# Two layers mixing SSD, attention and gated recurrence, with a feed-forward part

A Trainium2 kernel in Tile, and a series of changes to it. Each change is traced through the code, then its result is given.

The kernel keeps most activations feature-major as [128, 512] tiles and multiplies them with weights streamed from DRAM. Most weights and activations are split into a float32r high part and a low part, and fm, tm and tm_wide sum three products (hi·hi, hi·lo, lo·hi) per K step in a PSUM bank. The first layer runs a convolution with SSD over four chunks and a gated attention; the second runs a compressed and sparse attention with the hgrn recurrence, and a feed-forward part follows. DMA loads, ACT rounds most high parts and evaluates exponentials, DVE and POOL do elementwise work, and PE does the matmuls. Tags with fixed slot counts hold the tiles, and the scheduler derives semaphores and slot waits from the reads and writes.

## The inputs

The reference program's inputs, by name, type and shape:

~~~text
x: float32 [1, 512, 1024]
norm_pre: float32 [1, 1024]
w_in: float32 [1, 1024, 8720]
b_gate: float32 [1, 2048]
conv_w: float32 [1, 4, 1536]
conv_b: float32 [1, 1536]
dt_bias: float32 [1, 16]
a_log: float32 [1, 16]
d_skip: float32 [1, 16]
ssd_norm: float32 [1, 1024]
w_ssd_proj: float32 [1, 1024, 1024]
w_sb_proj: float32 [1, 1024, 1024]
w_out: float32 [1, 1024, 1024]
norm_post: float32 [1, 1024]
norm_mix_2: float32 [1, 1024]
w_in_2: float32 [1, 1024, 3352]
q_norm_2: float32 [1, 64]
k_norm_2: float32 [1, 3, 64]
cmp_pos_k_2: float32 [1, 32, 64]
cmp_pos_v_2: float32 [1, 32, 64]
cmp_k_w1_2: float32 [1, 2048, 128]
cmp_k_w2_2: float32 [1, 128, 64]
cmp_v_w1_2: float32 [1, 2048, 128]
cmp_v_w2_2: float32 [1, 128, 64]
hgrn_lb_logits_2: float32 [2, 512]
hgrn_o_norm_2: float32 [1, 128]
w_out_2: float32 [1, 1024, 1024]
norm_ffn_2: float32 [1, 1024]
w_gate_up_2: float32 [1, 1024, 5632]
w_down_2: float32 [1, 2816, 1024]
~~~

## The kernel

This version passes the check below. Parts that the changes do not touch are left out, as marked.

~~~python
import math
from contextlib import ExitStack, contextmanager
import numpy as np
import concourse.bass as bass
import concourse.tile as tile
from concourse import mybir
from concourse._compat import with_exitstack
F32 = mybir.dt.float32
F32R = mybir.dt.float32r
BF = mybir.dt.bfloat16
U8 = mybir.dt.uint8
AF = mybir.ActivationFunctionType
OP = mybir.AluOpType
AX = mybir.AxisListType
T = 512
D = 1024
KT = 8
EPS = 1e-6
NEG = -1e30
NCMP = 31
DFF = 2816
VEC = {}
# ... lines 23 to 29 left out
NVEC = _n
CST = ("ident", "tri", "strict", "negtri", "ones", "negones", "block", "sbneg", "diagneg",
# ... lines 32 to 61 left out
def fm_chunks(w):
    k, n = w.shape
    return np.ascontiguousarray(w.reshape(k // 128, 128, n // 128, 128).transpose(2, 1, 0, 3))
def tm_chunks(w):
    k, n = w.shape
    a = w.reshape(k // 512, 4, 128, n // 256, 256).transpose(3, 0, 2, 1, 4)
    return np.ascontiguousarray(a.reshape((k // 512) * (n // 256), 128, 4, 256))
def wide(w):
    return np.ascontiguousarray(w.reshape(KT, 128, -1).transpose(1, 0, 2))
def cols(v):
    return np.ascontiguousarray(np.asarray(v).reshape(-1, 128).T)
def prep(inp):
# ... lines 74 to 111 left out
    def put(name, x):
        s, n = VEC[name]
        v[:, s:s + n] = x
# ... lines 115 to 123 left out
    put("q_norm", cols(np.tile(inp["q_norm_2"][0], 2)))
    put("k_norm", np.tile(inp["k_norm_2"][0], (1, 2)).T)
# ... lines 126 to 135 left out
    return a
def bc(ap, n):
    return ap.unsqueeze(len(ap.shape)).to_broadcast(list(ap.shape) + [n])
def bcm(ap, n):
    p, f = ap.shape
    return ap.unsqueeze(1).to_broadcast([p, n, f])
@with_exitstack
def kernel_body(ctx: ExitStack, tc: tile.TileContext, A, out, dump=None):
    nc = tc.nc
    if dump is None:
        def dump(name, t):
            pass
    sb = ctx.enter_context(tc.tile_pool(name="sb", bufs=1))
    b1 = ExitStack()
    pool1 = b1.enter_context(tc.tile_pool(name="b1", bufs=1))
    dpool = ctx.enter_context(tc.tile_pool(name="dram", bufs=1, space=bass.MemoryType.DRAM))
    psum = ctx.enter_context(tc.tile_pool(name="psum", bufs=1, space=bass.MemoryType.PSUM))
    ACT, DVE, PE, POOL = nc.scalar, nc.vector, nc.tensor, nc.gpsimd
    BUFS = {"wr": 2, "wh": 3, "wl": 3, "H": 16, "X": 8, "RS": 1}
    BUFS1 = {"V": 16, "qk": 8, "ph": 6, "t1": 4, "t2": 3, "wt": 2, "to": 1, "sg": 5, "ga": 3, "zb": 2, "A": 8}
    cur = [pool1, BUFS1]
    def tt(tag, shape=(128, T), dt=F32, name=None):
        if tag in BUFS:
            return sb.tile(list(shape), dt, name=name or tag, tag=tag, bufs=BUFS[tag])
        return cur[0].tile(list(shape), dt, name=name or tag, tag=tag, bufs=cur[1][tag])
    def pt(tag, shape=(128, T)):
        bufs = {"d": 2, "l": 3, "o": 1, "s": 2}[tag]
        return psum.tile(list(shape), F32, name="ps_" + tag, tag=tag, bufs=bufs)
    @contextmanager
    def hot():
        with tc.high_priority(offset=100000):
            yield
    def al(tag):
        return lambda nm, sh=(128, T), dt=F32: tt(tag, sh, dt, nm)
    def act(o, i, f, **kw):
        return ACT.activation(o, i, f, **kw)
    def stt(o, a, s, b, op0, op1, eng=None):
        return (eng or DVE).scalar_tensor_tensor(o, a, s, b, op0=op0, op1=op1)
    def ts(o, a, s0, s1, op0, op1=None, eng=None):
        if op1 is None:
            return (eng or DVE).tensor_scalar(o, a, s0, None, op0=op0)
        return (eng or DVE).tensor_scalar(o, a, s0, s1, op0=op0, op1=op1)
    def tens(o, a, b, op, eng=None):
        return (eng or DVE).tensor_tensor(o, a, b, op=op)
    def mm(o, lhsT, rhs, start, stop, **kw):
        PE.matmul(o, lhsT=lhsT, rhs=rhs, start=start, stop=stop, **kw)
    ACT.preload_act_table_set("natural_log_exp_and_others")
    vec = sb.tile([128, NVEC], F32, name="vec")
    nc.sync.dma_start(vec, A["vec"])
    def V(name, i=0, n=1):
        s = VEC[name][0]
        return vec[:, s + i:s + i + n]
    ones = sb.tile([128, 128], F32, name="f_ones")
    POOL.memset(ones, 1.0)
    weng = [DVE]
    def weight(src, n):
        raw = tt("wr", (128, 1024))
        hi = tt("wh", (128, 1024), F32R)
        lo = tt("wl", (128, 1024), F32R)
        nc.sync.dma_start(raw[:, :n], src)
        act(hi[:, :n], raw[:, :n], AF.Copy)
        tens(lo[:, :n], raw[:, :n], hi[:, :n].bitcast(F32), OP.subtract, eng=weng[0])
        return hi, lo
    def split(src, name, alloc, scale=None, cols=T, parts=128, eng=None):
        hi, lo = alloc(name + "h", (128, cols), F32R), alloc(name + "l", (128, cols), F32R)
        h, l = hi[:parts], lo[:parts]
        if scale is None:
            act(h, src, AF.Copy)
            tens(l, src, h.bitcast(F32), OP.subtract, eng=eng)
        else:
            act(h, src, AF.Copy, scale=scale)
            stt(l, src, scale, h.bitcast(F32), OP.mult, OP.subtract)
        return hi, lo
    lo_half, hi_half = slice(0, 64), slice(64, 128)
    own = (lo_half, hi_half)
    other = (hi_half, lo_half)
    def stack_q(src, names, alloc, scale):
        out = []
        for a in range(2):
            t = alloc(f"{names}{a}", dt=F32R)
            act(t[own[a]], src[own[a]], AF.Copy, scale=scale)
            stt(t[other[a]], src[own[a]], scale, t[own[a]].bitcast(F32), OP.mult, OP.subtract)
            out.append(t)
        return out
    def stack_k(src, names, alloc):
        out = [alloc(f"{names}{a}", dt=F32R) for a in range(2)]
        lo = alloc(names + "l", dt=F32R)
        for a in range(2):
            t = out[a]
            act(t[own[a]], src[own[a]], AF.Copy)
            POOL.tensor_copy(t[other[a]], t[own[a]].bitcast(F32))
            tens(lo[own[a]], src[own[a]], t[own[a]].bitcast(F32), OP.subtract)
        return out, lo
    def split_w(x, w, hl):
        act(hl[0], x, AF.Copy, scale=w)
        stt(hl[1], x, w, hl[0].bitcast(F32), OP.mult, OP.subtract)
    def fm(w, m, R, ks=range(KT), tag="d", cols=slice(0, T), W=None):
        ps = pt(tag)[:, :cols.stop - cols.start]
        ks = list(ks)
        nk = len(ks)
        for k0 in range(0, nk, 8):
            n = min(8, nk - k0)
            lo_k = min(ks[k0:k0 + n])
            hi, lo = W or weight(A[w][m, :, lo_k:lo_k + n, :].rearrange("p k c -> p (k c)"), n * 128)
            for j in range(k0, k0 + n):
                k = ks[j]
                s = slice((k - lo_k) * 128, (k - lo_k + 1) * 128)
                mm(ps, hi[:, s], R[k][0][:, cols], j == 0, False)
                mm(ps, hi[:, s], R[k][1][:, cols], False, False)
                mm(ps, lo[:, s], R[k][0][:, cols], False, j == nk - 1)
        return ps
    def tm(w, g, R, tag="d"):
        W = [weight(A[w][2 * g + i].rearrange("p k c -> p (k c)"), 1024) for i in range(2)]
        for t in range(4):
            ps = pt(tag)
            c = slice(t * 128, (t + 1) * 128)
            for k in range(KT):
                hi, lo = W[k // 4]
                s = slice((k % 4) * 256, (k % 4 + 1) * 256)
                mm(ps[:, :256], R[k][0][:, c], hi[:, s], k == 0, False)
                mm(ps[:, :256], R[k][1][:, c], hi[:, s], False, False)
                mm(ps[:, :256], R[k][0][:, c], lo[:, s], False, k == KT - 1)
            yield t, ps[:, :256]
    def tm_wide(w, n, R, tags):
        ps = [pt(t)[:, :n] for t in tags]
        for k0 in range(0, KT, 3):
            k1 = min(KT, k0 + 3)
            W = weight(A[w][:, k0:k1, :].rearrange("p k c -> p (k c)"), (k1 - k0) * n)
# ... lines 264 to 271 left out
    def sigmoid(y, s, tmp=None):
        t = s if tmp is None else tmp
        act(t, y, AF.Abs)
        act(t, t, AF.Exp, scale=-1.0)
        act(t, t, AF.Ln, bias=1.0)
        stt(t, y, 0.0, t, OP.min, OP.subtract)
        act(s, t, AF.Exp)
    def sm_red(pool):
        return pool.tile([128, 8], F32, name="red", tag="red", bufs=4)
    eps = sb.tile([128, 1], F32, name="eps")
    POOL.memset(eps, EPS)
    def rsqrt_of(ps, n, cols=T, out=None):
        r = tt("sg") if out is None else out
        act(r[:, :cols], ps, AF.Ln, scale=1.0 / n, bias=eps)
        act(r[:, :cols], r[:, :cols], AF.Exp, scale=-0.5)
        return r
    def acc_sq(acc, src, first, cols=T):
        if first:
            act(acc, src, AF.Square)
        else:
            s = tt("sg", (128, cols))
            act(s, src, AF.Square)
            tens(acc, acc, s, OP.add)
    def bcast_sum(acc, lhsT=None, cols=T, tag="s"):
        ps = pt(tag)[:, :cols]
        mm(ps, ones if lhsT is None else lhsT, acc, True, True)
        return ps
    dump("mark:start", None)
    vt, at = al("V"), al("A")
    def w_fm(w, m):
        return weight(A[w][m].rearrange("p k c -> p (k c)"), 1024)
    W8 = w_fm("w_xbc", 8)
    weng[0] = POOL
    xT, XW = [], []
    for k in range(KT):
        t = vt(f"x{k}")
        nc.sync.dma_start(t, A["xT"][:, k, :])
        xT.append(t)
        hi = tt("t1" if k < 4 else "t2" if k < 7 else "zb", dt=F32R, name=f"xwh{k}")
        lo = tt("ph" if k < 6 else "qk", dt=F32R, name=f"xwl{k}")
        split_w(t, V("norm_pre", k), (hi, lo))
        XW.append((hi, lo))
        if k == 3:
            W9 = w_fm("w_xbc", 9)
    acc = tt("sg")
    for k in range(KT):
        acc_sq(acc, xT[k], k == 0)
    RS0 = rsqrt_of(bcast_sum(acc), D)
    rsc0 = sb.tile([128, 4], F32, name="rsc0")
    ps = pt("s")[:, :4]
    for t in range(4):
        mm(ps[:, t:t + 1], acc[:, t * 128:(t + 1) * 128], ones[:, 0:1], True, True)
    act(rsc0, ps, AF.Ln, scale=1.0 / D, bias=eps)
    act(rsc0, rsc0, AF.Exp, scale=-0.5)
    xb0 = {}
    def early(j, W=None):
        pf = fm("w_xbc", j, XW, W=W)
        xb0[j] = vt(f"xb{j}")
        tens(xb0[j], pf, RS0, OP.mult)
    early(8, W8)
    early(9, W9)
    V2 = {}
    halves = lambda t: t.rearrange("p (h x d) -> p h x d", x=2, d=64)
    def v_evac(t, g, ps, scale=1.0):
        V2[t, g] = vt(f"v{t}{g}", dt=F32R)
        hi, lo = halves(V2[t, g])[:, :, 0, :], halves(V2[t, g])[:, :, 1, :]
        pv = ps.rearrange("p (h d) -> p h d", d=64)
        act(hi, pv, AF.Copy, scale=scale)
        stt(lo, pv, scale, hi.bitcast(F32), OP.mult, OP.subtract)
    sm = lambda nm, n=64, dt=F32: pool1.tile([128, n], dt, name=nm)
    u, e, w1, m0, lp, dtt = (sm(f"dt_{i}") for i in range(6))
    v3 = lambda t, n=16: t.rearrange("p (c h) -> p c h", h=n)
    for t, ps in enumerate(tm_wide("w_v0", 272, XW, ("l", "l", "l", "o"))):
        stt(v3(u)[:, t, :], ps[:, 256:272], rsc0[:, t:t + 1], V("dt_bias", 0, 16), OP.mult, OP.add)
        v_evac(t, 0, ps[:, :256], rsc0[:, t:t + 1])
    early(10)
    early(11)
    R = []
    with hot():
        for k in range(KT):
            t = tt("sg")
            stt(t, xT[k], V("norm_pre", k), RS0, OP.mult, OP.mult)
            R.append(split(t, f"h{k}", al("H"), eng=POOL if k % 2 else DVE))
    cst0 = [tt("qk", name="cst0") for i in range(3)]
    for i in range(3):
        nc.sync.dma_start(cst0[i], A["cst"][:, i * T:(i + 1) * T])
    def C(name):
        i = CST.index(name)
        return cst0[i // 4][:, (i % 4) * 128:(i % 4 + 1) * 128]
    def Cf(name):
        t = sb.tile([128, 128], F32, name="f_" + name)
        POOL.tensor_copy(t, C(name))
        return t
    def Cr(name):
        t = pool1.tile([128, 128], F32R, name="r_" + name)
        POOL.tensor_copy(t, C(name))
        return t
    def Cb(name):
        t = sb.tile([128, 128], BF, name="b_" + name)
        POOL.tensor_copy(t, C(name))
        return t
    block, ident, tri = Cf("block"), Cf("ident"), Cf("tri")
# ... lines 374 to 382 left out
    tens(w1, w1, m0, OP.add)
    DVE.reciprocal(w1, w1)
    tens(w1, w1, e, OP.mult)
    tens(lp, lp, w1, OP.mult)
    tens(m0, m0, e, OP.mult)
    tens(lp, lp, m0, OP.add)
    stt(dtt, u, 0.0, lp, OP.max, OP.add)
    aneg = sm("aneg", 16)
    act(aneg, V("a_log", 0, 16), AF.Exp)
    adt = sm("adt")
    stt(v3(adt), v3(dtt), -1.0, aneg.unsqueeze(1).to_broadcast([128, 4, 16]), OP.mult, OP.mult)
    adh, adl = sm("adh", 64, F32R), sm("adl", 64, F32R)
    DVE.tensor_copy(adh, adt)
    tens(adl, adt, adh.bitcast(F32), OP.subtract)
    ps = pt("s")
    for i, L in enumerate((strict_r, ones_r)):
# ... lines 399 to 401 left out
    act(dec, ps[:, :128], AF.Exp)
    dte, cdec = v3(dec[:, 0:64]), v3(dec[:, 64:128])
    ps = pt("s")
    for c in range(4):
# ... lines 406 to 408 left out
    act(ecs, ps[:16], AF.Exp)
    ecr = tt("ga", dt=F32R, name="ecr")
    POOL.memset(ecr[:48].bitcast(F32), 0.0)
    DVE.tensor_copy(ecr[:16], ecs)
    tens(ecr[32:48], ecs, ecr[:16].bitcast(F32), OP.subtract)
    selr = []
    for i in range(2):
        t = tt("sg")
        nc.sync.dma_start(t[:48], A["cst"][:48, len(CST) * 128 + i * T:len(CST) * 128 + (i + 1) * T])
        selr.append(tt("zb", dt=F32R))
        DVE.tensor_copy(selr[i][:48], t[:48])
    dump("dtt", dtt); dump("adt", adt); dump("dec", dec)
    dump("mark:xbc", None)
    XBC = [None] * 12
    for j in [8, 9, 10, 11] + list(range(8)):
        y = vt(f"xs{j}") if j < 8 else at(f"bc{j}")
        if j in xb0:
            ps = xb0[j]
        else:
            ps = fm("w_xbc", j, R)
        with hot():
            act(y, ps, AF.Identity, scale=V("conv_w", 4 * j + 3), bias=V("conv_b", j))
            for i in (2, 1, 0):
                n = 3 - i
                stt(y[:, n:], ps[:, :T - n], V("conv_w", 4 * j + i), y[:, n:], OP.mult, OP.add)
        s = tt("sg")
        sigmoid(y, s)
        tens(y, y, s, OP.mult)
        XBC[j] = y
    for j in range(12):
        dump(f"xbc{j}", XBC[j])
    xs, Bm, Cm = XBC[:8], XBC[8:10], XBC[10:12]
    with hot():
        cbT, Btm = [], []
        for g in range(2):
            ps = pt("s")
            for c in range(4):
                s = slice(c * 128, (c + 1) * 128)
                mm(ps[:, s], Bm[g][:, s], Cm[g][:, s], True, True)
            t = at(f"cbT{g}")
            tens(t.rearrange("p (c l) -> p c l", c=4), ps.rearrange("p (c l) -> p c l", c=4), bcm(tri, 4), OP.mult)
            cbT.append(t)
            ps = pt("s")
            for c in range(3):
                s = slice(c * 128, (c + 1) * 128)
                PE.transpose(ps[:, s], Bm[g][:, s], ident)
            t = at(f"btm{g}", (128, 384))
            act(t, ps[:, :384], AF.Copy)
            Btm.append(t)
    dump("mark:z", None)
    M, Z = [], []
    for j in range(8):
        ps = fm("w_z", j, R)
        z = tt("X", name=f"z{j}")
        sigmoid(ps, z)
        tens(z, ps, z, OP.mult)
        Z.append(z)
    with hot():
        dump("mark:ssd", None)
        xdt, S = {}, {}
        for c in range(4):
            for g in range(2):
                ps = pt("l")
                for j in range(4):
                    PE.transpose(ps[:, j * 128:(j + 1) * 128], xs[4 * g + j][:, c * 128:(c + 1) * 128], ident)
                t = tt("qk", name=f"xdt{c}{g}")
                tens(t.rearrange("p (h d) -> p h d", h=8), ps.rearrange("p (h d) -> p h d", h=8),
                     bc(v3(dtt)[:, c, 8 * g:8 * g + 8], 64), OP.mult)
                xdt[c, g] = t
                if c == 3:
                    continue
                xw = tt("sg")
                tens(xw.rearrange("p (h d) -> p h d", h=8), t.rearrange("p (h d) -> p h d", h=8),
                     bc(dte[:, c, 8 * g:8 * g + 8], 64), OP.mult)
                ps = pt("o")
                mm(ps, Btm[g][:, c * 128:(c + 1) * 128], xw, True, True)
                S[c + 1, g] = tt("ph", name=f"S{c + 1}{g}")
                if c == 0:
                    act(S[1, g], ps, AF.Copy)
                else:
                    sn = S[c + 1, g]
                    tens(sn.rearrange("p (h d) -> p h d", h=8), S[c, g].rearrange("p (h d) -> p h d", h=8),
                         bc(cdec[:, c, 8 * g:8 * g + 8], 64), OP.mult)
                    tens(sn, sn, ps, OP.add)
        YN = []
        for g in range(2):
            acc = tt("sg")
            ys = []
            for Q in (2 * g, 2 * g + 1):
                at_c = []
                for c in range(4):
                    sr = []
                    for part in (adh, adl):
                        t = tt("t1", dt=F32R)
                        tens(t.rearrange("p (h l) -> p h l", h=4), bcm(tri, 4),
                             bc(part[:, c * 16 + 4 * Q:c * 16 + 4 * Q + 4].bitcast(F32), 128), OP.mult, eng=POOL)
                        sr.append(t)
                    ps = pt("l")
                    mm(ps, strict_r, sr[0], True, False)
                    mm(ps, strict_r, sr[1], False, True)
                    t = tt("t2")
                    act(t, ps, AF.Exp)
                    tens(t.rearrange("p (h l) -> p h l", h=4), t.rearrange("p (h l) -> p h l", h=4),
                         bcm(cbT[g][:, c * 128:(c + 1) * 128], 4), OP.mult)
                    at_c.append(t)
                for j in (2 * Q, 2 * Q + 1):
                    pd = pt("l")
                    for c in range(4):
                        for hh in range(2):
                            h = 2 * j + hh
                            mm(pd[hh * 64:hh * 64 + 64, c * 128:(c + 1) * 128],
                               xdt[c, g][:, (h % 8) * 64:(h % 8) * 64 + 64],
                               at_c[c][:, (h % 4) * 128:(h % 4 + 1) * 128], True, True)
# ... lines 522 to 524 left out
                           Cm[g][:, c * 128:(c + 1) * 128], True, True)
                    pe = pt("s")
                    mm(pe, selr[j // 4][:48, (j % 4) * 128:(j % 4 + 1) * 128], ecr[:48], True, True)
                    E = tt("wt")
                    act(E[:, 128:], pe[:, 128:], AF.Copy)
                    tens(E[:, 128:], E[:, 128:], po[:, 128:], OP.mult)
                    y = xs[j]
                    stt(y, y, V("d_skip", j), pd, OP.mult, OP.add)
                    tens(y[:, 128:], y[:, 128:], E[:, 128:], OP.add)
                    dump(f"y{j}", y)
                    tens(y, y, Z[j], OP.mult)
                    acc_sq(acc, y, j % 4 == 0)
                    ys.append((j, y))
            r = rsqrt_of(bcast_sum(acc), 512)
            for j, y in ys:
                stt(y, y, V("ssd_norm", j), r, OP.mult, OP.mult)
                YN.append(split(y, f"yn{j}", al("qk") if g == 0 else at))
    def load_v(gs):
        for g in gs:
            for t, ps in tm("w_v", g - 1, R):
                v_evac(t, g, ps)
    dump("mark:vw", None)
    load_v((1,))
    weng[0] = DVE
    for m in range(8):
        ps = fm("w_ssd", m, YN)
        t = tt("X", name=f"m{m}")
        act(t, ps, AF.Copy)
        M.append(t)
    load_v((2, 3))
    dump("mark:sb", None)
    O = []
    OFF = {0: 0, 1: 128, 2: 256, 3: 384}
    for p in range(8):
        ps = fm("w_ga", p, R, tag="s")
        y = tt("sg")
        with hot():
# ... lines 562 to 564 left out
        tens(M[p], M[p], t, OP.mult)
        ps = fm("w_zb", p, R, tag="s")
        y = tt("sg")
        with hot():
            act(y, ps, AF.Copy)
        z = tt("zb")
        sigmoid(y, z)
        tens(z, y, z, OP.mult)
        ps = fm("w_q", p, R)
        with hot():
            q = stack_q(ps, "q", al("qk"), 0.125)
        ps = fm("w_k", p, R)
        with hot():
            k, kl = stack_k(ps, "k", al("qk"))
        with hot():
            for a in range(2):
                h = 2 * p + a
                pp = slice(a * 64, a * 64 + 64)
                loc = {3: (0, 256), 2: (0, 0), 1: (1, 0), 0: (2, 0)}
                banks = [(3, 2), (1,), (0,)]
                width = [384, 384, 512]
                L = []
                for b, kts in enumerate(banks):
                    ps = pt("l")
                    for kt in kts:
                        o = loc[kt][1]
                        n = T - 128 * kt
                        dst = ps[:, o:o + n]
                        ks_ = slice(kt * 128, kt * 128 + 128)
                        qs = slice(kt * 128, T)
                        mm(dst, k[a][:, ks_], q[a][:, qs], kt == kts[0], False, skip_group_check=True)
# ... lines 596 to 600 left out
                for b, kts in enumerate(banks):
# ... lines 602 to 610 left out
                    for kt in kts:
# ... lines 612 to 614 left out
                        for k2 in range(3, kt - 1, -1):
                            x0, x1, xo = sp[k2]
                            w2 = T - 128 * k2
                            LT = negtri_r if k2 == kt else negones_r
# ... lines 619 to 637 left out
    MR = []
# ... lines 639 to 651 left out
    R = [(tt("H", dt=F32R, name=f"gh{m}"), tt("H", dt=F32R, name=f"gl{m}")) for m in range(8)]
    XS = dpool.tile([8, 128, T], F32, name="x1s")
    RS = tt("RS")
    rsc = sb.tile([128, 4], F32, name="rsc")
    HF = T // 2
# ... lines 657 to 691 left out
    pool2 = b2.enter_context(tc.tile_pool(name="b2", bufs=1))
    cur[:] = [pool2, {"q2": 10, "kv": 6, "vv": 2, "hv": 4, "hk": 4, "pt": 6, "P": 2, "PT": 6, "PC": 4, "to": 1, "sg": 5}]
    dump("mark:b2", None)
    sm2 = lambda nm, n=64, dt=F32: pool2.tile([128, n], dt, name=nm)
# ... lines 696 to 701 left out
    LM = lambda i: lmask[:, i * 128:(i + 1) * 128]
# ... lines 703 to 705 left out
    def nrm(w, m, tag="d", W=None):
        ps = fm(w, m, R, tag=tag, W=W)
        t = tt("sg")
        tens(t, ps, RS, OP.mult)
        return t
    def hgrn(h):
# ... lines 712 to 723 left out
        with tc.high_priority(offset=50000):
            U = tt("pt", name="U")
# ... lines 726 to 730 left out
            for c in range(4):
                s = slice(c * 128, (c + 1) * 128)
                mm(ps[:, s], k[:, s], q[:, s], True, True)
            DVE.copy_predicated(A3, bcm(LM(0), 4), ps.rearrange("p (c t) -> p c t", c=4))
            Ax = [tt("X", name="ax0"), tt("X", name="ax1")]
            px = [None, None]
            for lv, m in enumerate((1, 2, 4, 8, 16, 32, 64, 128, 256)):
                F = tt("pt")
# ... lines 739 to 742 left out
                if m > 1:
                    act(ev[:, :, 0, :], Uv[:, :, 0, :], AF.Exp)
                    tens(Fv[:, :, 0, :], kv[:, :, 0, :], ev[:, :, 0, :], OP.mult)
                else:
                    DVE.tensor_copy(Fv[:, :, 0, :], kv[:, :, 0, :])
                tens(Fv[:, :, 1, :], qv[:, :, 1, :], ev[:, :, 1, :], OP.mult)
                if m <= 64:
                    ps = pt("l")
                    for c in range(4):
                        s = slice(c * 128, (c + 1) * 128)
                        mm(ps[:, s], F[:, s], F[:, s], True, True)
                    DVE.copy_predicated(A3, bcm(LM(lv + 1), 4), ps.rearrange("p (c t) -> p c t", c=4))
                elif m == 128:
                    for i in range(2):
                        px[i] = pt("s")
                    mm(px[0][:, 0:128], F[:, 0:128], F[:, 128:256], True, True)
                    mm(px[1][:, 256:384], F[:, 256:384], F[:, 384:512], True, True)
                else:
                    mm(px[0][:, 128:384], F[:, 0:128], F[:, 256:512], True, True)
                    mm(px[1][:, 0:256], F[:, 128:256], F[:, 256:512], True, True)
                if m < 256:
                    tot_u = Pv[:, :, 1, m - 1:m].to_broadcast([128, T // (2 * m), m])
                    tot_p = Pv[:, :, 0, m - 1:m].to_broadcast([128, T // (2 * m), m])
                    tens(Uv[:, :, 0, :], Uv[:, :, 0, :], tot_u, OP.add, eng=POOL)
                    tens(Pv[:, :, 1, :], Pv[:, :, 1, :], tot_p, OP.add, eng=POOL)
            for i in range(2):
                act(Ax[i][:, :384], px[i][:, :384], AF.Copy)
            po = pt("o")
            hs = slice(h * 128, (h + 1) * 128)
            for c in range(4):
                s = slice(c * 128, (c + 1) * 128)
                mm(po[:, s], HV[c][:, hs], Ai[:, s], c == 0, False, skip_group_check=True)
            mm(po[:, 128:], HV[0][:, hs], Ax[0][:, :384], False, False, skip_group_check=True)
            mm(po[:, 256:], HV[1][:, hs], Ax[1][:, :256], False, False, skip_group_check=True)
            mm(po[:, 384:], HV[2][:, hs], Ax[1][:, 256:384], False, True, skip_group_check=True)
            o = tt("sg")
            act(o, po, AF.Square)
            r = rsqrt_of(bcast_sum(o), 128)
            o2 = tt("X", name=f"hm{h}")
            stt(o2, po, V("o_norm"), r, OP.mult, OP.mult)
        return o2
    def head_norm(ps, w, nm):
        o = tt("sg")
        act(o, ps, AF.Square)
        r = rsqrt_of(bcast_sum(o, block), 64, out=o)
        t = ps
        stt(t, ps, w, r, OP.mult, OP.mult)
        dump(nm, t)
        return t
    KC, VC = None, None
    CW = [weight(A["w_kv"][2 + i].rearrange("p k c -> p (k c)"), 1024) for i in range(2)]
    cps = [pt("d") for i in range(2)]
    for c in (slice(0, HF), slice(HF, T)):
        for ps, (hi, lo) in zip(cps, CW):
            for k in range(KT):
                s = slice(k * 128, (k + 1) * 128)
                mm(ps[:, c], hi[:, s], R[k][0][:, c], k == 0, False)
                mm(ps[:, c], hi[:, s], R[k][1][:, c], False, False)
                mm(ps[:, c], lo[:, s], R[k][0][:, c], False, k == KT - 1)
    craw = []
    for ps in cps:
        with hot():
            t = tt("sg")
            tens(t, ps, RS, OP.mult)
            craw.append(t)
    for i, (w1n, pos, w2) in enumerate((("w_c1k", "pos_k", "cw2k"), ("w_c1v", "pos_v", "cw2v"))):
        with hot():
            ps = craw[i]
            stk = cur[0].tile([128, 768], F32, name="stk", tag="stk", bufs=1)
            sv = stk.rearrange("p (g t) -> p g t", g=3)
            POOL.memset(sv[:, 2, :], 0.0)
            POOL.tensor_copy(sv[:, 2, 0:16], V(pos, 0, 16))
            for g in range(2):
                for par in range(2):
                    act(sv[par * 64:par * 64 + 64, g, :], ps[g * 64:g * 64 + 64, par::2], AF.Copy)
            raws = []
            for b in range(4):
                if i == 0:
                    raw = tt("PT", name="w1")
                else:
                    if b % 2 == 0:
                        wt2 = tt("P", (128, 1280), name="w1")
                    raw = wt2[:, (b % 2) * T:(b % 2 + 1) * T]
                nc.sync.dma_start(raw, A[w1n][:, b * 4:(b + 1) * 4, :].rearrange("p k c -> p (k c)"))
                raws.append(raw)
            ph = pt("s")
            for ii in range(16):
                L = raws[ii // 4][:, (ii % 4) * 128:(ii % 4 + 1) * 128]
                mm(ph[:, :93].rearrange("p (g j) -> p g j", g=3), L, sv[:, :, ii:ii + 241:8], ii == 0, ii == 15)
            bias = sm2(f"cb{i}", 1)
            act(bias, ph[:, 62:63], AF.Copy)
            x, y = sm2(f"cx{i}", 62), sm2(f"cy{i}", 62)
            act(x, ph[:, :62], AF.Identity, bias=bias)
            tens(y, x, x, OP.mult)
            ts(y, y, 2 * 0.044715 * math.sqrt(2 / math.pi), 2 * math.sqrt(2 / math.pi), OP.mult, OP.add)
            tens(y, y, x, OP.mult)
            z = sm2(f"cz{i}", 62)
            sigmoid(y, z)
            tens(x, x, z, OP.mult)
            if i == 0:
                w2d = sm2("w2d", 128)
                for b in range(2):
                    DVE.tensor_copy(w2d[:, b * 64:b * 64 + 64], V(w2, 0, 64))
                pk = pt("s")
                mm(pk[:, :62], w2d, x, True, True)
                kc = sm2("kc", 32)
                POOL.memset(kc, 0.0)
                for g in range(2):
                    act(kc[g * 64:g * 64 + 64, :NCMP], pk[g * 64:g * 64 + 64, g * 31:g * 31 + 31], AF.Copy)
                o = sm2("kcs", 32)
                act(o, kc, AF.Square)
                pk = pt("s")
                mm(pk[:, :32], block, o, True, True)
                r = rsqrt_of(pk[:, :32], 64, 32)
                stt(kc, kc, V("k_norm", 0), r[:, :32], OP.mult, OP.mult)
                dump("kcn", kc)
                kz = tt("sg", name="kz")
                POOL.memset(kz, 0.0)
                for j in range(4):
                    DVE.tensor_copy(kz[:, j * 160:j * 160 + 32], kc)
                KC = stack_k(kz, "kcz", al("PT"))
            else:
                VC = []
                for g in range(2):
                    x4 = sm2(f"x4{g}", 128)
                    POOL.memset(x4, 0.0)
                    DVE.tensor_copy(x4.rearrange("p (r j) -> p r j", r=4)[:, :, :31],
                                    x[:, g * 31:g * 31 + 31].unsqueeze(1).to_broadcast([128, 4, 31]))
                    pv = pt("s")
                    mm(pv[:, :64], x4, V(w2, 0, 64), True, True)
                    v = sm2(f"vc{g}", 128, F32R)
                    act(v[:, :64], pv[:, :64], AF.Copy)
                    tens(v[:, 64:], pv[:, :64], v[:, :64].bitcast(F32), OP.subtract)
                    VC.append(v)
    dump("mark:q2", None)
    Q2 = []
    for j in range(4):
        ps = nrm("w_q2", j, "l" if j < 3 else "d")
        Q2.append(stack_q(head_norm(ps, V("q_norm"), f"nq{j}"), f"nq{j}", al("q2"), 0.125))
    KS = []
    for i in range(2):
        ps = nrm("w_kv", i)
        KS.append(stack_k(head_norm(ps, V("k_norm", 1 + i), f"nk{i}"), f"nk{i}", al("kv")))
    VS = [tt("vv", (128, 1024), F32R) for i in range(2)]
    gts = sm2("gts", 96)
    gv = gts.rearrange("p (b h r) -> p b h r", b=4, r=3)
    for t, ps in enumerate(tm_wide("w_vv", 280, R, ("l", "l", "l", "d"))):
        ts(gts[:, t * 24:(t + 1) * 24], ps[:, 256:280], rsc[:, t:t + 1], None, OP.mult)
        for i in range(2):
            v = halves(VS[i][:, t * 256:(t + 1) * 256])
            hi, lo = v[:, :, 0, :], v[:, :, 1, :]
            pv = ps[:, i * 128:(i + 1) * 128].rearrange("p (h d) -> p h d", d=64)
            act(hi, pv, AF.Copy, scale=rsc[:, t:t + 1])
            stt(lo, pv, rsc[:, t:t + 1], hi.bitcast(F32), OP.mult, OP.subtract)
    sigmoid(gts, gts, sm2("gtt", 96))
    with hot():
        dump("mark:cmp", None)
        PC = [(tt("PC", name="pch", dt=F32R), tt("PC", name="pcl", dt=F32R)) for g in range(2)]
# ... lines 901 to 937 left out
    HV = [tt("hv", name=f"hv{t}") for t in range(4)]
# ... lines 939 to 953 left out
    NM, HO = [], []
    POFF = (0, 128, 384, 768)
    for j in range(4):
        HO.append(hgrn(j))
        mh, ml = tt("q2", dt=F32R, name=f"nm{j}h"), tt("q2", dt=F32R, name=f"nm{j}l")
        with hot():
            for g in range(2):
# ... lines 961 to 966 left out
                for i in range(2):
# ... lines 968 to 970 left out
                    P = [Pt[:, POFF[b]:POFF[b] + 128 * (b + 1)] for b in range(4)]
# ... lines 972 to 1017 left out
    HM = []
# ... lines 1019 to 1026 left out
    MIX = NM + HM
    R = [(tt("H", dt=F32R, name=f"fh{m}"), tt("H", dt=F32R, name=f"fl{m}")) for m in range(8)]
# ... lines 1029 to 1048 left out
    pool3 = b3.enter_context(tc.tile_pool(name="b3", bufs=1))
    cur[:] = [pool3, {"act": 44, "sg": 6}]
    G = []
# ... lines 1052 to 1068 left out
_INS = ("xT", "vec", "cst", "w_xbc", "w_v0", "w_z", "w_q", "w_k", "w_v", "w_zb", "w_ga", "w_gb", "w_ssd", "w_sb",
        "w_out", "w_q2", "w_kv", "w_vv", "w_hq", "w_hf", "w_hi", "w_hg", "w_out2", "w_gu", "w_down",
        "w_c1k", "w_c1v")
def kernel(**inputs):
# ... lines 1073 to 1076 left out
    A = {n: nc.dram_tensor(f"in_{n}_dram", arrays[n].shape, mybir.dt.from_np(arrays[n].dtype),
                           kind="ExternalInput").ap() for n in _INS}
    out = nc.dram_tensor("out_0_dram", (KT, 128, T), F32, kind="ExternalOutput").ap()
# ... lines 1080 to 1085 left out
~~~

## The check

Each version is built for the chip and then run in the instruction-level simulator with its race detector on. The run must end, and the outputs must be finite and agree with the reference within bounds. A version can fail by a data race (a PSUM bank conflict among them), a semaphore race, a deadlock, NaN or inf, wrong values, a read of memory that it has not written, or a refusal by the build. The simulator fills memory that was never written with NaN and refuses most reads of bytes that still belong to an earlier tile. Tile gives a tile its slot at its first write; tiles of one tag take their slots in the order in which the code first writes them, while other ready work may be reordered; a deadlock over slots is found when the kernel is built.

## Change 1, to the kernel above

~~~diff
--- before.py
+++ after.py
@@ -425,7 +425,7 @@
         if j in xb0:
             ps = xb0[j]
         else:
-            ps = fm("w_xbc", j, R)
+            ps = fm("w_xbc", j, R, tag="dl"[j % 2])
         with hot():
             act(y, ps, AF.Identity, scale=V("conv_w", 4 * j + 3), bias=V("conv_b", j))
             for i in (2, 1, 0):
@@ -466,8 +466,9 @@
     with hot():
         dump("mark:ssd", None)
         xdt, S = {}, {}
-        for c in range(4):
-            for g in range(2):
+        YN = []
+        for g in range(2):
+            for c in range(4):
                 ps = pt("l")
                 for j in range(4):
                     PE.transpose(ps[:, j * 128:(j + 1) * 128], xs[4 * g + j][:, c * 128:(c + 1) * 128], ident)
@@ -490,8 +491,6 @@
                     tens(sn.rearrange("p (h d) -> p h d", h=8), S[c, g].rearrange("p (h d) -> p h d", h=8),
                          bc(cdec[:, c, 8 * g:8 * g + 8], 64), OP.mult)
                     tens(sn, sn, ps, OP.add)
-        YN = []
-        for g in range(2):
             acc = tt("sg")
             ys = []
             for Q in (2 * g, 2 * g + 1):
~~~

The change alternates the w_xbc projections between PSUM tags "d" and "l", and moves the building of xdt and S inside the per-group loop that produces YN. Two things are to be checked: whether the eight "qk" slots can serve the second group's xdt tiles while the first group's YN tiles wait for w_ssd, and whether each "l" projection is evacuated before its slot is needed again.

Tag "qk" has 8 slots. Pass g = 0 writes xdt[0, 0] to xdt[3, 0], which the pd matmuls of Q = 0 and 1 read and free. `YN.append(split(y, f"yn{j}", al("qk") if g == 0 else at))` then writes a high and a low tile for j = 0 to 3: 8 tiles in 8 slots. Pass g = 1 next asks for xdt[0, 1] with `t = tt("qk", name=f"xdt{c}{g}")`, behind those eight in tag order.

The eight are read by `ps = fm("w_ssd", m, YN)`, and every m runs over `ks=range(KT)`, so each projection needs YN[4] to YN[7] too. Those come from `stt(y, y, V("d_skip", j), pd, OP.mult, OP.add)`, whose pd matmuls read xdt[c, 1]. The circle closes: xdt[0, 1] waits for w_ssd, w_ssd for YN[4], and YN[4] for xdt[0, 1].

The projections j = 1, 3, 5, 7 are each evacuated by one `act` and three `stt` reads that need no "qk" slot, so that place holds. The build cannot place xdt[0, 1].

Verdict: it deadlocks.

Result: the version deadlocked.

~~~text
DeadlockException: Deadlock detected!
Tile t1_1595 (needed by I-1596, InstTensorTensor from kernel.py::179) is waiting for a slot of tag 't1' (without tag= or offset=, a tile's tag is its name) of pool 'b1' (bufs=4); all of that tag's slots are held by t1_1575, t1_1577, t1_1585, t1_1587.
Tile ps_l_1567 (needed by I-1568, InstMatmult from kernel.py::474) is waiting for a slot of tag 'l' of pool 'psum' (bufs=3); all of that tag's slots are held by ps_l_1526, ps_l_1539, ps_l_1553.
Tile wt_1716 (needed by I-1717, InstActivation from kernel.py::171) is waiting for a slot of tag 'wt' (without tag= or offset=, a tile's tag is its name) of pool 'b1' (bufs=2); all of that tag's slots are held by wt_1630, wt_1652.
[cut]
~~~

## Change 2, to the kernel above

~~~diff
--- before.py
+++ after.py
@@ -195,6 +195,16 @@
         nc.sync.dma_start(raw[:, :n], src)
         act(hi[:, :n], raw[:, :n], AF.Copy)
         tens(lo[:, :n], raw[:, :n], hi[:, :n].bitcast(F32), OP.subtract, eng=weng[0])
+        return hi, lo
+    def weight_halves(src, tag):
+        hi = tt("wh", (128, 1024), F32R)
+        lo = tt("wl", (128, 1024), F32R)
+        for i in range(2):
+            c = slice(i * T, (i + 1) * T)
+            raw = tt(tag)
+            nc.sync.dma_start(raw, src[:, c])
+            act(hi[:, c], raw, AF.Copy)
+            tens(lo[:, c], raw, hi[:, c].bitcast(F32), OP.subtract)
         return hi, lo
     def split(src, name, alloc, scale=None, cols=T, parts=128, eng=None):
         hi, lo = alloc(name + "h", (128, cols), F32R), alloc(name + "l", (128, cols), F32R)
@@ -425,7 +435,7 @@
         if j in xb0:
             ps = xb0[j]
         else:
-            ps = fm("w_xbc", j, R)
+            ps = fm("w_xbc", j, R, tag="dl"[j % 2])
         with hot():
             act(y, ps, AF.Identity, scale=V("conv_w", 4 * j + 3), bias=V("conv_b", j))
             for i in (2, 1, 0):
@@ -455,6 +465,7 @@
             t = at(f"btm{g}", (128, 384))
             act(t, ps[:, :384], AF.Copy)
             Btm.append(t)
+    weng[0] = DVE
     dump("mark:z", None)
     M, Z = [], []
     for j in range(8):
~~~

The change adds an uncalled helper weight_halves, alternates the w_xbc projections between PSUM tags "d" and "l", and sets weng[0] back to DVE before the w_z projections. Two things are to be checked: whether the odd projections release their "l" slots to the later users of that tag, and whether the DVE subtractions into "wl" keep their order behind the ACT writes of hi.

xb0 covers j = 8 to 11, so of these projections only j = 1, 3, 5, 7 take "l" banks; the tag has three slots. Each bank is read by `act(y, ps, AF.Identity, ...)` and three `stt` calls, which besides the bank need only vec and y. y is a "V" tile: x0 to x7, xb8 to xb11 and four V2 tiles fill the 16 slots. The projection reads R, and R was made from `stt(t, xT[k], V("norm_pre", k), RS0, OP.mult, OP.mult)`, the last printed read of xT, so the eight xT slots come free for xs0 to xs7. No reader waits for a later "l" tile, and the SSD transposes follow j = 7.

In weight, `act(hi[:, :n], raw[:, :n], AF.Copy)` writes hi and the `tens` into lo reads it, so the scheduler puts a semaphore wait between ACT and DVE. The three "wl" slots return after the matmuls of earlier projections; the w_z "d" banks are freed by `tens(z, ps, z, OP.mult)`, with 8 "X" slots for 8 Z tiles. raw and hi both start at partition 0, so the different-quadrant hazard of the Trainium skill's page "VectorE: DVE Perf Modes" does not arise. weight_halves has no caller.

Verdict: it passes the check.

Result: the version passed the check.

## Change 3, to the kernel above

~~~diff
--- before.py
+++ after.py
@@ -488,12 +488,11 @@
                 else:
                     sn = S[c + 1, g]
                     tens(sn.rearrange("p (h d) -> p h d", h=8), S[c, g].rearrange("p (h d) -> p h d", h=8),
-                         bc(cdec[:, c, 8 * g:8 * g + 8], 64), OP.mult)
+                         bc(cdec[:, c, 8 * g:8 * g + 8], 64), OP.mult, eng=POOL)
                     tens(sn, sn, ps, OP.add)
-        YN = []
+        YN, GN = [], []
         for g in range(2):
             acc = tt("sg")
-            ys = []
             for Q in (2 * g, 2 * g + 1):
                 at_c = []
                 for c in range(4):
@@ -506,7 +505,7 @@
                     ps = pt("l")
                     mm(ps, strict_r, sr[0], True, False)
                     mm(ps, strict_r, sr[1], False, True)
-                    t = tt("t2")
+                    t = tt("ga" if c % 2 else "t2")
                     act(t, ps, AF.Exp)
                     tens(t.rearrange("p (h l) -> p h l", h=4), t.rearrange("p (h l) -> p h l", h=4),
                          bcm(cbT[g][:, c * 128:(c + 1) * 128], 4), OP.mult)
@@ -534,11 +533,10 @@
                     dump(f"y{j}", y)
                     tens(y, y, Z[j], OP.mult)
                     acc_sq(acc, y, j % 4 == 0)
-                    ys.append((j, y))
-            r = rsqrt_of(bcast_sum(acc), 512)
-            for j, y in ys:
-                stt(y, y, V("ssd_norm", j), r, OP.mult, OP.mult)
-                YN.append(split(y, f"yn{j}", al("qk") if g == 0 else at))
+                    hl = (tt("A" if g else "qk", dt=F32R, name=f"yn{j}h"), tt("X", dt=F32R, name=f"yn{j}l"))
+                    split_w(y, V("ssd_norm", j), hl)
+                    YN.append(hl)
+            GN.append(rsqrt_of(bcast_sum(acc), 512, out=tt("to" if g else "RS")))
     def load_v(gs):
         for g in gs:
             for t, ps in tm("w_v", g - 1, R):
~~~

The change moves the S decay product to POOL, spreads the at_c tiles over "t2" and "ga", and splits YN with ssd_norm alone, keeping each group's reciprocal root in GN. Two things are to be checked: whether each group's GN factor reaches that group's share of the w_ssd product, and whether "X" slots held by YN low parts come free when M needs them.

`split_w(y, V("ssd_norm", j), hl)` scales y by ssd_norm alone, and the roots go to GN. `ps = fm("w_ssd", m, YN)` sums k = 0 to 7, both groups, in one bank, and `act(t, ps, AF.Copy)` copies that sum to M. No line there applies GN, and one sum of two groups cannot take two factors, so M would lack the normalization. That is a fault of values and needs a run; the next one stops the build.

Tag "X" has 8 slots. Z[0] to Z[7] leave them after `tens(y, y, Z[j], OP.mult)`, and the low parts of YN[0] to YN[7] take all eight. Every w_ssd projection reads all eight low parts, so none is released before m = 7 has read it. `t = tt("X", name=f"m{m}")` for m = 0 needs one of these slots to empty its bank.

The banks of m = 0 and m = 1 hold both "d" slots, so m = 2 cannot start and m = 7 is never reached. M[0] waits for m = 7, which waits for a "d" bank that only M[0] or M[1] can empty.

Verdict: it deadlocks.

Result: the version deadlocked.

~~~text
DeadlockException: Deadlock detected!
Tile m0_1921 (needed by I-1922, InstActivation from kernel.py::171) is waiting for a slot of tag 'X' of pool 'sb' (bufs=8); all of that tag's slots are held by yn0l_1438, yn1l_1466, yn2l_1534, yn3l_1562, yn4l_1634, yn5l_1662, yn6l_1730, yn7l_1758.
Tile ps_d_1956 (needed by I-1963, InstMatmult from kernel.py::181) is waiting for a slot of tag 'd' of pool 'psum' (bufs=2); all of that tag's slots are held by ps_d_1890, ps_d_1923.
Tile wh_2057 (needed by I-2060, InstActivation from kernel.py::171) is waiting for a slot of tag 'wh' (without tag= or offset=, a tile's tag is its name) of pool 'sb' (bufs=3); all of that tag's slots are held by wh_1958, wh_1991, wh_2024.
[cut]
~~~

## Change 4, to the kernel above

~~~diff
--- before.py
+++ after.py
@@ -808,7 +808,7 @@
     for i, (w1n, pos, w2) in enumerate((("w_c1k", "pos_k", "cw2k"), ("w_c1v", "pos_v", "cw2v"))):
         with hot():
             ps = craw[i]
-            stk = cur[0].tile([128, 768], F32, name="stk", tag="stk", bufs=1)
+            stk = tt("vv", (128, 1024), name="stk")[:, :768]
             sv = stk.rearrange("p (g t) -> p g t", g=3)
             POOL.memset(sv[:, 2, :], 0.0)
             POOL.tensor_copy(sv[:, 2, 0:16], V(pos, 0, 16))
@@ -840,7 +840,7 @@
             sigmoid(y, z)
             tens(x, x, z, OP.mult)
             if i == 0:
-                w2d = sm2("w2d", 128)
+                w2d = tt("pt")[:, :128]
                 for b in range(2):
                     DVE.tensor_copy(w2d[:, b * 64:b * 64 + 64], V(w2, 0, 64))
                 pk = pt("s")
~~~

The change takes stk from the "vv" tag as a 768-column view of a 1024-column tile, and takes w2d from the "pt" tag instead of a tile of its own. Two things are to be checked: whether both stk tiles release their "vv" slots before the VS tiles need them, and whether every column of w2d that the pk matmul reads has been written.

Tag "vv" has 2 slots, first written by stk of i = 0, stk of i = 1, VS[0] and VS[1]. All are 1024 columns of 4 bytes. Each stk is read by the 16 matmuls into ph, which need raws from "PT" or "P" and an "s" bank that the two `act` reads of ph empty. None of these needs VS, so VS[0] and VS[1] wait only for earlier work, and both slots return. The view is also fully written: sv[:, 2, :] by the memset, sv[:, 0, :] and sv[:, 1, :] by four `act` calls over both partition halves, 256 columns each. The largest column read in a group is 15 + 240 = 255.

The loop `for b in range(2):` writes w2d columns 0 to 63 and 64 to 127. `mm(pk[:, :62], w2d, x, True, True)` reads exactly this 128-column view; the other 384 columns of the "pt" tile have no reader. The scheduler orders the DVE copies before that matmul through w2d. x comes from ph without a "pt" tile, so the matmul runs and returns one of the six slots before hgrn's tiles in tag order.

Verdict: it passes the check.

Result: the version passed the check.

## Change 5, on top of change 4

~~~diff
--- before.py
+++ after.py
@@ -782,7 +782,7 @@
             stt(o2, po, V("o_norm"), r, OP.mult, OP.mult)
         return o2
     def head_norm(ps, w, nm):
-        o = tt("sg")
+        o = tt("pt")
         act(o, ps, AF.Square)
         r = rsqrt_of(bcast_sum(o, block), 64, out=o)
         t = ps
~~~

The change allocates the scratch tile o in head_norm, which holds the squares and then the reciprocal root, from tag "pt" instead of "sg". Two things are to be checked: whether the six "pt" slots cover w2d, the head_norm tiles and the later hgrn tiles in their first-write order, and whether bcast_sum has read the squares before rsqrt_of overwrites o.

Tag "pt" has 6 slots. The printed order of first writes is w2d, then o for four Q2 calls and two KS calls of head_norm, then hgrn's tiles: seven tiles ahead of hgrn's. The seventh takes a slot that an earlier tile returns. w2d is released by `mm(pk[:, :62], w2d, x, True, True)`, which needs no head_norm result, and each o by `stt(t, ps, w, r, OP.mult, OP.mult)`. stack_q then writes 8 of 10 "q2" tiles and stack_k 6 of 6 "kv" tiles, so none of the seven waits for hgrn. However many "pt" tiles hgrn holds, those before it all come free.

`act(o, ps, AF.Square)` writes the squares over all 512 columns, and the matmul in bcast_sum reads them into an "s" bank. In rsqrt_of, `act(r[:, :cols], ps, AF.Ln, scale=1.0 / n, bias=eps)` overwrites o, but its input is that very bank, so the semaphore on the matmul's completion orders it behind the read. The Exp follows on the same tile, and the DVE `stt` reads r after it. The tile has the same [128, 512] shape as the "sg" one.

Verdict: it passes the check.

Result: the version passed the check.
